# A change to a kernel

A Trainium2 kernel in raw Bass. Each change is traced through the code before it is run; then its result is given, and at the end why.

## The inputs

From the reference program:

~~~python
D_MODEL = 1024
BATCH = 1
SEQ = 256
DEPTH = 1
HEAD_DIM = 64
A_GROUPS = 4
A_WIDTH = A_GROUPS * HEAD_DIM
CHUNK = 128
B_HEADS = 6
B_WIDTH = B_HEADS * HEAD_DIM
DIL_PAIRS = ((128, 1), (512, 4), (2048, 16))
C_HEADS_PER_GROUP = 2
C_GROUPS = len(DIL_PAIRS)
C_HEADS = C_GROUPS * C_HEADS_PER_GROUP
C_WIDTH = C_HEADS * HEAD_DIM
C_DILATIONS = tuple(d for (w, d) in DIL_PAIRS for _ in range(C_HEADS_PER_GROUP))
N_OFFSETS = DIL_PAIRS[0][0] // DIL_PAIRS[0][1] + 1
MIX_WIDTH = A_WIDTH + B_WIDTH + C_WIDTH
IN_WIDTH = 2 * A_WIDTH + 3 * B_WIDTH + 3 * C_WIDTH
Q_BLOCK = 128
D_FF = 2816
CONV_WIDTH = 3
ROPE_THETA = 10000.0
EPS = 1e-6
N_MOD = 6
DEPTH_2 = 2
GRID_W = 64
N_HEADS = 16
N_KV_HEADS = 4
HEAD_DIM_2 = D_MODEL // N_HEADS
GROUP = N_HEADS // N_KV_HEADS
ATTN_QKV = N_HEADS * HEAD_DIM_2 + 2 * N_KV_HEADS * HEAD_DIM_2
GLA_HEADS = 4
GLA_DK = D_MODEL // 2 // GLA_HEADS
GLA_DV = D_MODEL // GLA_HEADS
GLA_QK = GLA_HEADS * GLA_DK
GLA_V = GLA_HEADS * GLA_DV
def setup_inputs(seed=0):
    out = dict(first_inputs(seed))
    for name, value in second_inputs(seed + 1).items():
        if name != "x":
            out[name + "_2"] = value
    return out
def setup_inputs(seed=0):
    import zlib
    import numpy as np
    out = dict(_drawn_inputs(seed))
    spreads = {}
    factors = {'g_sgu': 3.627,
     'conv_b': 2.971,
     'attn_q_norm_2': 8.0,
     'attn_k_norm_2': 6.744,
     'gla_b_gate_2': 3.091,
     'gla_out_norm_2': 3.114}
    for name, (base, spread) in spreads.items():
        noise = np.random.default_rng([zlib.crc32(name.encode()), seed]).standard_normal(out[name].shape)
        drawn = base * np.exp(spread * noise) if base else spread * noise
        out[name] = __import__('jax').numpy.asarray(drawn.astype(out[name].dtype))
    for name, factor in factors.items():
        out[name] = (out[name] * factor).astype(out[name].dtype)
    return out
~~~

## The kernel

This version passes the check below. Parts that the changes do not touch are left out, as marked.

~~~python
from contextlib import ExitStack
import numpy as np
import concourse.bass as bass
from concourse import mybir
ALU = mybir.AluOpType
ACT = mybir.ActivationFunctionType
AX = mybir.AxisListType
F32 = mybir.dt.float32
F32R = mybir.dt.float32r
P = 128
D = 1024
S = 256
KT = D // P
# ... lines 14 to 20 left out
CHUNK = KT * S
RAW_SLOTS = 4
SPLIT_SLOTS = 3
# ... lines 24 to 33 left out
FIRST_CHUNKS = 4
# ... lines 35 to 50 left out
ROWS = [
# ... lines 52 to 87 left out
    out["after"], out["twice"] = np.tile(k > q, (1, TT)), np.tile(1.0 + (k == q), (1, TT))
    out["scan_fwd"] = np.broadcast_to(t % P != 0, (P, S))
    out["scan_bwd"] = np.broadcast_to(t % P != P - 1, (P, S))
    inv = (f(10000.0) ** (-np.arange(0, HD, 2, dtype=f) / f(HD))).astype(f)
    out["inv_freq"] = (np.where(r % 32 < 16, -1.0, 1.0) * inv[16 * (r % 64 // 32) + r % 16])[:, None]
    out["eps"] = np.full((P, 1), EPS)
    out["one"] = np.ones((P, 1))
    return np.ascontiguousarray(np.concatenate([np.asarray(out[n], f) for n in CONST_W], 1))
def weight_stream():
# ... lines 97 to 103 stand in the diff
        s += [("out", n)] + [ada.pop(0) for _ in range(ADA_BESIDE_OUT[n])]
    s += [("gate", 0), ("val", 0)] + ada
    for i in range(1, FF_STEPS + 1):
        s += [("gate", i), ("val", i)] if i < FF_STEPS else []
        s += [("down", i - 1)]
    s += [("qkv", n) for n in range(6)]
    s += [("wo", n) for n in range(4)]
    for layer in range(2):
        if layer == 1:
            s += [("gla", n) for n in range(13)]
# ... lines 114 to 118 left out
STREAM = weight_stream()
LOAD_OF = {key: n for n, key in enumerate(STREAM)}
SPLITS = [key for key in STREAM if key[0] != "ada"]
SPLIT_OF = {key: n for n, key in enumerate(SPLITS)}
def schedule():
    ada = [("ada", p, q) for p in range(2, 6) for q in range(4)]
# ... lines 125 to 141 stand in the diff
                  ("win_c", 4), ("win_c", 5), ("win_d", 1), ("split", 1, 3), ("stick_c", 2), ("mod", 3),
                  ("win_d", 2), ("split", 1, 4), ("split", 1, 5), ("split", 1, 6), ("split", 1, 7)]}
    for n in range(FIRST_CHUNKS, 11):
        s.append(("in", n))
        s += [ada.pop(0) for _ in range(ADA_BESIDE[n])]
        s += extra.get(n, [])
    s.append(("gains", 1))
    for n in range(4):
        s += [("mod", 4)] if n == 3 else []
        s += [("project", "out", n)] + [ada.pop(0) for _ in range(ADA_BESIDE_OUT[n])]
    s += [("gains", 2), ("ada", 5, 0), ("root", 1), ("quarters", 1), ("ada", 5, 1), ("total", 1), ("ada", 5, 2),
          ("scaled", 1), ("ada", 5, 3)]
    for i in range(FF_STEPS + 1):
        s += [("ff_up", i)] if i < FF_STEPS else []
        s += [("mod", 5), ("gains", 3)] if i == 1 else []
# ... lines 157 to 172 left out
    for layer in range(2):
        i = 4 + 2 * layer
        if layer == 1:
            s += [("unscaled", 5)] + [("squares", 5, n) for n in range(4)]
            s += [("gla", 0), ("gla", 1, 0), ("quarters", 5), ("gla", 1, 1), ("total", 5)]
            s += [("gla_in", 0), ("gla_in", 1), ("gla", 2), ("gla_in", 2), ("logits", 0), ("gla", 3), ("gate", 0),
                  ("gla_in", 3), ("gla", 4), ("gate", 1), ("gla_in", 4), ("logits", 1), ("gla", 5),
                  ("keys", 0), ("r_cols", 5), ("gate", 2), ("gla_in", 5)]
            s += [("gla", 6), ("keys", 1), ("gate", 3), ("gla_in", 6), ("gla", 7), ("keys", 2), ("mix", 0),
                  ("gla_in", 7), ("keys", 3), ("gla", 8), ("mix", 1), ("gla_in", 8), ("gla", 9), ("gla_in", 9), ("mixed", 0),
                  ("mix", 2), ("mixed", 1), ("gla", 10), ("gla_in", 10), ("head_sum", 0), ("head_sum", 1),
                  ("head_root", 0), ("head_root", 1), ("mixed", 2), ("mix", 3), ("head_norm", 0), ("head_norm", 1)]
            s += [("silu", j) for j in range(4)] + [("gla", 11), ("gla_in", 11), ("mixed", 3), ("silu", 4), ("silu", 5)]
            s += [("head_gate", j) for j in range(4)] + [("split", 7, k) for k in range(4)]
            s += [("gla", 12), ("gla_in", 12), ("silu", 6), ("silu", 7), ("head_sum", 2), ("head_sum", 3),
# ... lines 188 to 190 left out
        s += [("unscaled", i)] + [("squares", i, n) for n in range(4)] + [("mlp_up", layer, 0), ("quarters", i)]
        s += [("mlp_up", layer, 1, 0), ("total", i), ("mlp_act", layer, 0), ("mlp_up", layer, 1, 1)]
        for n in range(1, MLP_STEPS + 1):
            s += [("mlp_up", layer, n)] if 1 < n < MLP_STEPS else []
# ... lines 195 to 204 left out
LAST_USE = {0: ("in", 10), 1: ("out", 3), 2: ("val", FF_STEPS - 1), 3: ("qkv", 5), 4: ("wo", 3),
            5: ("mlp_in", 0, MLP_STEPS - 1), 6: ("gla", 12), 7: ("gla_out", 3), 8: ("mlp_in", 1, MLP_STEPS - 1)}
FIRST_USE = {("out", 0), ("gate", 0), ("qkv", 0), ("mlp_in", 0, 0), ("mlp_in", 1, 0)}
USES = {"in": 0, "out": 1, "gate": 2, "val": 2, "qkv": 3, "gla": 6}
def build(nc, a, out, known):
    marks, banks, counts, sems = {}, {}, {}, {}
    ctx = ExitStack()
    with ctx:
# ... lines 213 to 218 left out
        def mark(name, *event, by=1):
            counts[name] = counts.get(name, 0) + by
            assert (name, *event) not in marks, (name, event)
            marks[(name, *event)] = (name, counts[name])
            return sem(name), by
# ... lines 224 to 226 left out
        def at(*event):
            name, value = (event[0], 1) if known is None else known[0][event]
            return sem(name), value
        raw = sb("raw", [P, RAW_SLOTS, CHUNK])
        w_hi = sb("w_hi", [P, SPLIT_SLOTS, CHUNK], F32R)
        w_lo = sb("w_lo", [P, SPLIT_SLOTS, CHUNK], F32R)
        const = sb("const", [P, CONST_COLS])
        rows = sb("rows", [P, len(ROWS), P])
        cols = sb("cols", [P, N_COLS])
        mod = sb("mod", [P, 48])
        gain = sb("gain", [P, 4, KT])
        c_rep = sb("c_rep", [P, KT, 32])
        ada = sb("ada", [P, 2, D])
# ... lines 240 to 247 left out
        arena = sb("arena", [P, 48 * S])
# ... lines 249 to 269 left out
        def evacuated(*job):
            name = "act_read" if known is not None and ("act_read", *job) in known[0] else "dve_read"
# ... lines 272 to 286 left out
        def bank(*job):
            return psum[0 if known is None else known[1][job]]
        u_t, v_tok, v_nrm = area(0, 2), area(2, 2), area(4, 2)
        bq_t, bk_t = area(6, 3), area(12, 3)
        vals = arena[:, 15 * S:21 * S].rearrange("p (t c) -> p t c", t=TT)
        cqk, cq_t, ck_t = area(21, 6), area(27, 3), area(33, 3)
        w_sp_r = arena[:, 0:2 * S].rearrange("p (g s) -> p g s", g=4)
        w_sp_t = arena[:, 46 * S:48 * S].rearrange("p (g s) -> p g s", g=4)
        angle = area(38, 6)
        b_sp_b = arena[:, 45 * S:46 * S].rearrange("p (m s) -> p m s", m=2)
        def tiles(idx, k):
            return (a_hi[:, k, :], a_lo[:, k, :]) if idx == 7 and k < 4 else (h_hi[:, k, :], h_lo[:, k, :])
        def stick(h):
            if h < 4:
                return arena[:, 21 * S + h * SP3:21 * S + (h + 1) * SP3]
            return work[:, 6 * (h - 4):6 * (h - 4) + 2, :].rearrange("p n s -> p (n s)")[:, 0:SP3]
        def win_p(h):
            return arena[:, 36 * S + h * SP3:36 * S + (h + 1) * SP3]
        def win_pt(h):
            return arena[:, 27 * S + h * SP3:27 * S + (h + 1) * SP3]
# ... lines 307 to 314 left out
        gv = arena[:, 14 * S:22 * S].rearrange("p (t c) -> p t c", t=TT)
# ... lines 316 to 319 left out
        g_last = ada[:, 1, :]
        w_gate = ada[:, 0, :].rearrange("p (n e) -> p n e", n=2)
        x_rows = work[:, :, :].rearrange("p n s -> p (n s)").rearrange("p (t c) -> p t c", t=TT)
        y_rows = raw[:, 0:2, 0:D]
# ... lines 324 to 326 left out
        def pair_small(t, first):
            o = 16 * (t % 2) + 4 * first
            return small[:, o:o + 4]
        def wview(buf, slot, kt):
            return buf[:, slot, :].rearrange("p (k c) -> p k c", k=kt)
        def chunk(buf, slot, key):
            if key == ("gla", 0):
                return wview(buf, slot, KT)[:, :, 0:P].rearrange("p k (g c) -> p k g c", g=4)
            return buf[:, slot, :]
        def chunk_raw(slot, key):
            if key == ("gla", 0):
                return wview(raw, slot, KT)[:, :, 0:32].rearrange("p k (g c) -> p k g c", g=1).broadcast_to([P, KT, 4, 32])
            return raw[:, slot, :]
        QK = 2 * 3 * S
        def banded(buf, slot):
            return buf[:, slot, 0:QK].rearrange("p (n g h i) -> p n g h i", g=2, h=2, i=16)
        def banded_raw(slot):
            return raw[:, slot, 0:QK].rearrange("p (n h g i) -> p n g h i", g=2, h=2, i=16)
# ... lines 345 to 350 stand in the diff
        @block.sync
        def _(sp):
            def column_chunk(w, c0, n=S):
                return w[:, c0:c0 + n].rearrange("(k p) c -> p k c", p=P)
            def row_chunk(w, r0):
                return w[r0:r0 + S, :].rearrange("(k p) c -> p k c", p=P)
            def sources(key):
                kind, n = key[0], key[-1]
                if kind == "ada" and key[1] < 2:
                    return [(0, column_chunk(a["w_ada"][0], key[1] * D + n * S))], KT
                if kind == "ada":
                    return [(0, row_chunk(a["w_ada"][0][:, key[1] * D:(key[1] + 1) * D], n * S))], 2
                if kind == "in":
                    c0 = IN_COLS[n]
                    if isinstance(c0, tuple):
                        return [(j * P, column_chunk(a["w_in"][0], c, P)) for j, c in enumerate(c0)], KT
                    return [(0, column_chunk(a["w_in"][0], c0))], KT
                if kind == "gla" and n == 0:
                    return [(0, column_chunk(a["gla_w_in_2"][0], GLA_IN - 32, 32))], KT
# ... lines 370 to 375 left out
                if kind == "qkv":
                    w = a["attn_w_qkv_2"][0]
                    if n == K_CHUNK or n == V_CHUNK:
                        return [(0, column_chunk(w, D + n * S))], KT
                    c0 = 2 * S * ((n - 2) // 2) + P * ((n - 2) % 2)
                    return [(P * j + HD * e, column_chunk(w, c0 + S * e + HD * j, HD)) for j in range(2) for e in range(2)], KT
                w, c0 = {
                    "out": lambda: (a["w_out"][0], n * S), "gate": lambda: (a["w_up"][0], n * S),
                    "val": lambda: (a["w_up"][0], D_FF + n * S),
                    "gla": lambda: (a["gla_w_in_2"][0], GLA[n] * S),
                    "mlp_in": lambda: (a["mlp_w_in_2"][key[1]], n * S),
                }[kind]()
                return [(0, column_chunk(w, c0))], KT
            def load_rows(j):
                at_row = 0
                for name, n in ROWS[j].items():
                    if name in ("q_norm", "k_norm"):
                        g = a[f"attn_{name}_2"]
                        for e in range(2):
                            sp.dma_start(rows[at_row:at_row + 1, j, e * HD:(e + 1) * HD], g)\
                                .then_inc(*mark(f"rows{j}_landed", name, e, by=16))
                    else:
                        if name == "b_gate":
                            v = a["gla_b_gate_2"][0]
                        elif name.startswith("conv_w"):
                            v = a["conv_w"][0, int(name[-1]):int(name[-1]) + 1]
                        else:
                            v = a[{"norm_mix": "norm_mix_2", "norm_mlp": "norm_mlp_2",
                                   "out_norm": "gla_out_norm_2"}.get(name, name)]
                        v = v.rearrange("(n p) -> n p", p=P) if len(v.shape) == 1 else \
                            v.rearrange("o (n p) -> (o n) p", p=P)
                        sp.dma_start(rows[at_row:at_row + n, j, :], v)\
                            .then_inc(*mark(f"rows{j}_landed", name, by=16))
                    at_row += n
            def load_const(part):
                o, n = CONST_PARTS[part]
                sp.dma_start(const[:, o:o + n], a["const"][:, o:o + n]).then_inc(*mark(f"{part}_landed", 0, by=16))
            def load_positions():
# ... lines 414 to 425 stand in the diff
                       LOAD_OF[("gate", 4)]: lambda: load_const("late_const")}
            load_rows(0)
            load_const("const")
            for n, key in enumerate(STREAM):
                if n in between:
                    between[n]()
                if n >= RAW_SLOTS:
                    old = STREAM[n - RAW_SLOTS]
                    if old[0] == "ada":
                        sp.wait_ge(*at("ada_added", *old[1:]))
                    else:
                        sp.wait_ge(*at("w_lo", SPLIT_OF[old]))
                slot = n % RAW_SLOTS
                if key[0] == "rows_in":
                    for j, (c0, cols_n, o) in enumerate(((IN_COLS[0], 3 * S, 0), (IN_COLS[FIRST_CHUNKS - 1], S, QK))):
                        dst = raw[:, slot, o:o + 2 * cols_n].rearrange("p (k c) -> p k c", k=2)
                        event = (n,) if j else (n, "part", j)
                        sp.dma_start(dst, row_chunk(a["w_in"][0][:, c0:c0 + cols_n], key[1] * S))\
                            .then_inc(*mark(f"raw_landed{slot}", *event, by=16))
                    continue
                if key[0] == "wo":
                    t, c0 = key[1] // 2, 512 * (key[1] % 2)
                    w = a["attn_w_o_2"][0][:, c0:c0 + 512].rearrange("(t e j p) c -> t e p j c", t=2, e=2, j=4)
                    for e in range(2):
                        event = (n,) if e else (n, "part", e)
                        sp.dma_start(wview(raw, slot, 4)[HD * e:HD * e + HD, :, :], w[t, e])\
                            .then_inc(*mark(f"raw_landed{slot}", *event, by=16))
                    continue
                parts, kt = sources(key)
                for j, (c0, src) in enumerate(parts):
                    dst = wview(raw, slot, kt)[:, :, c0:c0 + src.shape[2]]
                    event = (n,) if j == len(parts) - 1 else (n, "part", j)
                    sp.dma_start(dst, src).then_inc(*mark(f"raw_landed{slot}", *event, by=16))
            for t in range(TT):
                sp.wait_ge(*at("y_right", t))
                sp.dma_start(out[0, t * P:(t + 1) * P, 512:D], y_rows[:, t, 512:D])\
                    .then_inc(*mark("out_landed", t, by=16))
            sp.wait_ge(*at("out_landed", TT - 1))
            sp.wait_ge(*at("out_left_landed", TT - 1))
        @block.scalar
        def _(act):
            done = {"hi": 0}
            def weights_upto(n):
                while done["hi"] <= min(n, len(SPLITS) - 1):
                    m = done["hi"]
                    r = LOAD_OF[SPLITS[m]]
                    act.wait_ge(*landed(r))
# ... lines 473 to 481 stand in the diff
                        act.activation(chunk(w_hi, m % SPLIT_SLOTS, SPLITS[m]), chunk_raw(r % RAW_SLOTS, SPLITS[m]),
                                       ACT.Copy).then_inc(*mark("w_hi", m))
                    done["hi"] += 1
            def ahead(key):
                weights_upto(SPLIT_OF[key] + SPLIT_SLOTS - 1)
            def high(idx, k, src, func=ACT.Copy, **kw):
# ... lines 488 to 491 left out
                elif idx == 7 or idx == 8:
                    if k == 4 and idx == 7:
                        act.wait_ge(*at("chunk_used", SPLIT_OF[LAST_USE[6]]))
                    if k in (4, 6) and idx == 8:
                        act.wait_ge(*at("chunk_used", SPLIT_OF[("gla_out", k // 2)]))
                elif k == 0 and idx > 0:
                    act.wait_ge(*at("chunk_used", SPLIT_OF[LAST_USE[idx - 1]]))
                act.activation(tiles(idx, k)[0], src, func, **kw).then_inc(*mark("high", idx, k))
# ... lines 500 to 510 left out
            def quarters(i):
                act.wait_ge(*at("job", "quarter", i))
                n = 2 if i == 2 else 1
                act.activation(work[:, 0:n, :].rearrange("p n s -> p (n s)"), bank("quarter", i)[:, 0:n * S], ACT.Copy)\
                    .then_inc(*mark("act_read", "quarter", i))
            def sums():
                act.wait_ge(*at("job", "sum", 2))
                act.activation(rstd[:, :], bank("sum", 2)[:, 0:S], ACT.Ln, scale=1.0 / (32 * D), bias=cst("eps"))\
# ... lines 519 to 522 left out
                act.activation(spare[:, 0, :], spare[:, 1, :], ACT.Ln, scale=1.0 / (32 * D), bias=cst("eps"))\
# ... lines 524 to 527 left out
            def total(i):
                act.wait_ge(*at("job", "sum", i))
                act.activation(rstd[:, :], bank("sum", i)[:, 0:S], ACT.Ln, scale=1.0 / (32 * D), bias=cst("eps"))\
# ... lines 531 to 533 left out
            def copy(job, dst, func=ACT.Copy, **kw):
                act.wait_ge(*at("job", *job))
                act.activation(dst, bank(*job)[:, 0:S], func, **kw).then_inc(*mark("act_read", *job))
            def setup():
                act.dma_start(x_rows, a["x"][0].rearrange("(t p) c -> p t c", p=P)).then_inc(*mark("x_landed", 0, by=16))
# ... lines 539 to 542 left out
            def ada_sums(p, q):
                if q == 3:
                    act.wait_ge(*at("ada_added", p, 3))
                    if p > 1:
                        act.wait_ge(*(at("job", "mod", p - 2, 3) if p < 4 else at("job", "mod", p - 2)))
                    act.activation(ada[:, p % 2, 0:512], bank("ada", p)[:, :], ACT.Copy).then_inc(*mark("act_read", "ada", p))
            def part(p, q):
                act.wait_ge(*at("ada_added", p, q))
                act.activation(ada[:, p, q * S:q * S + S], bank("ada", p, q)[:, 0:S], ACT.Copy)\
                    .then_inc(*mark("act_read", "ada", p, q))
            def turn_x():
                for j in range(0, 4, 2):
                    act.wait_ge(*at("job", "x", j))
                    act.activation(x_t[:, 2 * j:2 * j + 2, :], bank("x", j)[:, :].rearrange("p (k s) -> p k s", k=2),
                                   ACT.Copy).then_inc(*mark("act_read", "x", j))
# ... lines 558 to 571 left out
            def first(q):
                act.wait_ge(*at("dve_read", "mod", 0, q))
                for k in (2 * q, 2 * q + 1):
                    act.wait_ge(*at("normed", 0, k))
                    high(0, k, y_t[:, k, :], ACT.Identity, bias=mod[:, k:k + 1])
            def scaled(i):
                for k in range(KT):
                    act.wait_ge(*at("normed", i, k))
                    high(SET_OF_NORM[i], k, y_t[:, k, :], ACT.Identity, bias=mod[:, 24 * i + k:24 * i + k + 1])
            def evict(n):
                act.wait_ge(*at("job", "in", n, 1))
                for m in range(2):
                    t = 2 * n + m
                    dst, scale = (cqk[:, t, :], 0.125 if t < 3 else 1.0) if n < 3 else (bq_t[:, t - 6, :], 0.125)
                    act.activation(dst, first_sum(n, m), ACT.Copy, scale=scale).then_inc(*mark("act_read", "in", n, m))
            def take_in(n):
                for m in range(2):
                    job = ("in", n, m)
                    t = 2 * n + m
                    if n == IN_U:
                        act.wait_ge(*at("job", "w_sp", 0))
# ... lines 593 to 613 left out
            def stick_a(h):
# ... lines 615 to 623 left out
            def win_a(h):
# ... lines 625 to 634 left out
            def win_c(h):
                act.wait_ge(*at("job", "win_t", h))
                act.activation(win_pt(h), bank("win_t", h)[:, 0:SP3], ACT.Copy).then_inc(*mark("act_read", "win_t", h))
            def project(kind, n):
                ahead((kind, n))
            def ff_up(i):
                if i == 1:
                    act.wait_ge(*at("ada_added", 5, 3))
# ... lines 643 to 665 left out
                for f in range(2):
                    act.wait_ge(*at("ff_product", i, f))
                    if i >= 2 and f == 0:
                        act.wait_ge(*at("chunk_used", SPLIT_OF[("down", i - 2)]))
# ... lines 670 to 732 left out
            def mlp_up(layer, i, m=0):
                if m == 0:
                    ahead(("mlp_in", layer, i))
                if (layer, i) == (0, 2):
                    act.wait_ge(*at("w_gate_zero", 0))
                    for h in range(4):
                        for j in range(2):
                            r = 32 * h + 16 * j
                            act.dma_start(w_gate[r:r + 16, j, h * P:h * P + P],
                                          a["gla_w_gate_up_2"][0, j][:, h * P:h * P + P])\
                                .then_inc(*mark("w_gate_landed", h, j, by=16))
                    act.dma_start(g_last, a["final_norm_2"].rearrange("(o n) -> o n", o=1).broadcast_to([P, D]))\
                        .then_inc(*mark("g_last_landed", 0, by=16))
            def mlp_act(layer, i):
                for f in range(2):
                    act.wait_ge(*at("dve_read", "mlp_in", layer, i, f))
                    if i >= 2 and f == 0:
                        act.wait_ge(*at("chunk_used", SPLIT_OF[("mlp_out", layer, i - 2)]))
                    act.activation(a_hi[:, 2 * (i % 2) + f, :], ff_g[:, f, :], ACT.Square)\
                        .then_inc(*mark("hidden_hi", "mlp_out", layer, i, f))
            def gla(n, m=0):
# ... lines 754 to 760 left out
            def silu(j):
                act.wait_ge(*at("dve_read", "gla", 9 + j // 2, j % 2))
# ... lines 763 to 780 left out
            def mix(h):
# ... lines 782 to 784 left out
                act.activation(pair[:, h % 2, :, :], bank("pair_fwd", h)[:, :].rearrange("p (t s) -> p t s", t=TT),
                               ACT.Copy).then_inc(*mark("act_read", "pair_fwd", h))
# ... lines 787 to 801 left out
            def down_rows(i):
                ahead(("mlp_out", 1, i))
            def finish():
                act.wait_ge(*at("w_lo", len(SPLITS) - 1))
                for t in range(TT):
# ... lines 807 to 814 left out
                    act.activation(small[:, 70 + t:71 + t], small[:, 66 + t:67 + t], ACT.Ln, scale=1.0 / D,
# ... lines 816 to 824 left out
                    act.dma_start(out[0, t * P:(t + 1) * P, 0:512], y_rows[:, t, 0:512])\
                        .then_inc(*mark("out_left_landed", t, by=16))
            steps = {"setup": setup, "ada": ada_sums, "turn_x": turn_x, "sines": sines, "root": root, "round": round_first, "part": part, "evict": evict, "first": first, "scaled": scaled,
                     "split": split, "silu": silu, "unscaled": unscaled,
                     "squares": squares, "quarters": quarters, "total": total, "in": take_in, "v_norm": v_norm,
                     "stick_a": stick_a, "stick_b": stick_b, "win_a": win_a, "win_b": win_b, "win_c": win_c,
                     "project": project, "heads_out": heads_out, "ff_up": ff_up, "down": down, "qkv": qkv, "q_a": q_a,
                     "sums": sums, "k_a": k_a, "k_b": k_b, "values": values, "q_scale": q_scale, "att_exps": att_exps, "att_b": att_b,
                     "att_y": att_y, "mlp_up": mlp_up, "mlp_act": mlp_act, "gla": gla, "gla_in": gla_in, "gate": gate, "mix": mix,
# ... lines 834 to 838 left out
        def _(dve):
            done = {"lo": 0}
            def weights_lo_upto(n):
                while done["lo"] <= min(n, len(SPLITS) - 1):
                    m = done["lo"]
                    key = SPLITS[m]
                    r = LOAD_OF[key]
                    dve.wait_ge(*landed(r))
                    dve.wait_ge(*at("w_hi", m))
                    if key[0] == "rows_in":
                        low, full, high = banded(w_lo, m % SPLIT_SLOTS), banded_raw(r % RAW_SLOTS), banded(w_hi, m % SPLIT_SLOTS)
                        for h in range(2):
                            dve.tensor_tensor(low[:, :, :, h, :], full[:, :, :, h, :], high[:, :, :, h, :].bitcast(F32),
                                              ALU.subtract).then_inc(*mark("w_lo_banded", m, h))
                        dve.tensor_tensor(w_lo[:, m % SPLIT_SLOTS, QK:CHUNK], raw[:, r % RAW_SLOTS, QK:CHUNK],
                                          w_hi[:, m % SPLIT_SLOTS, QK:CHUNK].bitcast(F32), ALU.subtract).then_inc(*mark("w_lo", m))
                    else:
                        dve.tensor_tensor(chunk(w_lo, m % SPLIT_SLOTS, key), chunk_raw(r % RAW_SLOTS, key),
                                          chunk(w_hi, m % SPLIT_SLOTS, key).bitcast(F32), ALU.subtract)\
                            .then_inc(*mark("w_lo", m))
                    done["lo"] += 1
# ... lines 860 to 866 stand in the diff
                ahead(("mlp_out", 1, i))
            def qkv(n, m=0):
                if n == 0:
                    dve.wait_ge(*at("late_const_landed", 0))
                if m == (1 if n == 3 else 0):
                    ahead(("qkv", n))
            def gla(n, m=0):
                if m == 0:
                    ahead(("gla", n))
            def mlp_up(layer, i, m=0):
                if m == 0:
                    ahead(("mlp_in", layer, i))
# ... lines 879 to 902 left out
            def heads_out(q, half):
                if half == 0:
                    ahead(("wo", q))
# ... lines 906 to 914 left out
            def columns(j):
                dve.wait_ge(*at("job", "rows", j))
                o = COL_AT[next(iter(ROWS[j]))]
                n = sum(ROWS[j].values())
                dve.tensor_copy(cols[:, o:o + n], bank("rows", j)[:, 0:n]).then_inc(*mark("dve_read", "rows", j))
                same(("cols", j), ("dve_read", "rows", j))
            def setup():
                columns(0)
            def turn_x():
# ... lines 924 to 929 left out
            def angles():
# ... lines 931 to 941 left out
                for j, part in enumerate(TWO_PI):
                    dve.wait_ge(*at("reduce", 3 + j))
                    dve.scalar_tensor_tensor(out=angle[:, 4, :], in0=angle[:, 5, :], scalar=-part,
# ... lines 945 to 954 left out
            def mask_w_sp():
                dve.wait_ge(*at("more_const_landed", 0))
                for g in range(4):
                    dve.wait_ge(*at("job", "w_sp", 0))
                    dve.tensor_tensor(w_sp_t[:, g, :], bank("w_sp", 0)[:, g * P:(g + 1) * P], cst("upto"), ALU.mult)\
                        .then_inc(*(mark("dve_read", "w_sp", 0) if g == 3 else mark("w_sp_masked", g)))
            def modulation(p, q=None):
                if q is not None:
                    dve.wait_ge(*at("job", "mod", p, q))
                    o = KT * p + 2 * q
                    groups = bank("mod", p, q)[:, 0:S:32].rearrange("p (b g) -> p b g", g=4)
                    dve.tensor_reduce(mod[:, o:o + 2], groups, AX.X, ALU.add).then_inc(*mark("mod_summed", p, q))
                    dve.wait_ge(*at("mod_summed", p, q))
                    dve.wait_ge(*at("cols", 1))
                    dve.tensor_tensor(mod[:, o:o + 2], mod[:, o:o + 2], col("b_ada", o, 2), ALU.add)\
                        .then_inc(*mark("dve_read", "mod", p, q))
                    return
                dve.wait_ge(*at("job", "mod", p))
                sums = mod[:, KT * p:KT * p + KT].rearrange("p (h b) -> p b h", h=2)
                bias = col("b_ada", KT * p, KT).rearrange("p (h b) -> p b h", h=2)
                groups = bank("mod", p)[:, 0:512:32].rearrange("p (b k h) -> p b h k", k=2, h=2)
                dve.tensor_reduce(sums, groups, AX.X, ALU.add).then_inc(*mark("mod_summed", p))
                dve.wait_ge(*at("mod_summed", p))
                dve.tensor_tensor(sums, sums, bias, ALU.add).then_inc(*mark("dve_read", "mod", p))
            def gains(n, q=0):
                if n == 0:
                    dve.wait_ge(*at("dve_read", "mod", 1, q))
                    k = slice(2 * q, 2 * q + 2)
                    dve.scalar_tensor_tensor(out=gain[:, 0, k], in0=mod[:, KT + 2 * q:KT + 2 * q + 2], scalar=1.0,
                                             in1=col("g_mix", 2 * q, 2), op0=ALU.add, op1=ALU.mult)\
                        .then_inc(*mark("gains", 0, q))
                elif n == 1:
                    dve.wait_ge(*at("dve_read", "mod", 2))
                    dve.tensor_scalar(gain[:, 2, :], mod[:, 16:24], 1.0, None, ALU.add).then_inc(*mark("gains", 1))
                elif n == 2:
                    dve.wait_ge(*at("dve_read", "mod", 4))
                    dve.scalar_tensor_tensor(out=gain[:, 1, :], in0=mod[:, 32:40], scalar=1.0,
                                             in1=col("g_ffn", 0, KT), op0=ALU.add, op1=ALU.mult)\
                        .then_inc(*mark("gains", 2))
                else:
                    dve.wait_ge(*at("dve_read", "mod", 5))
                    dve.tensor_scalar(gain[:, 3, :], mod[:, 40:48], 1.0, None, ALU.add).then_inc(*mark("gains", 3))
                    dve.wait_ge(*at("gains", 3))
            def normed(i, k):
                dve.scalar_tensor_tensor(out=y_t[:, k, :], in0=x_t[:, k, :], scalar=gain[:, i, k:k + 1],
                                         in1=rstd[:, :], op0=ALU.mult, op1=ALU.mult).then_inc(*mark("normed", i, k))
            def quarter_normed(i, q):
                dve.wait_ge(*at("rstd", i))
# ... lines 1003 to 1009 stand in the diff
                dve.scalar_tensor_tensor(out=h_lo[:, k, :], in0=y_t[:, k, :], scalar=mod[:, 24 * i + k:24 * i + k + 1],
                                         in1=h_hi[:, k, :].bitcast(F32), op0=ALU.add, op1=ALU.subtract)\
                    .then_inc(*mark("low", SET_OF_NORM[i], k))
            def first(q):
                for k in (2 * q, 2 * q + 1):
                    low_of_scaled(0, k)
            def scaled(i):
                dve.wait_ge(*at("rstd", i))
                dve.wait_ge(*at("gains", 2 * i))
                for k in range(KT + 1):
                    if k < KT:
                        normed(i, k)
                    if k > 0:
                        low_of_scaled(i, k - 1)
            def rope(n):
# ... lines 1025 to 1054 left out
            def gate_mix():
# ... lines 1056 to 1072 left out
            def stick_a(h):
# ... lines 1074 to 1086 left out
            def win_a(h):
# ... lines 1088 to 1128 left out
            def project(kind, n):
                i = NEXT_NORM[kind]
                ahead((kind, n), 2 if n >= 2 else 1)
                for m in range(2):
                    k = 2 * n + m
                    dve.wait_ge(*at("job", kind, n, m))
                    if kind == "out":
                        if k == 0:
                            dve.wait_ge(*at("gains", 1))
# ... lines 1138 to 1175 left out
            def mlp_act(layer, i):
                if (layer, i) == (0, 1):
                    dve.memset(ada[:, 0, :], 0.0).then_inc(*mark("w_gate_zero", 0))
# ... lines 1179 to 1215 left out
            def turn(dst, src, *event):
# ... lines 1217 to 1222 left out
                dve.stream_shuffle(swapped, src, SWAPPED).then_inc(*mark("turn_swapped", *event))
                dve.tensor_tensor(own, src, both("axial_cos"), ALU.mult).then_inc(*mark("turn_cos", *event))
# ... lines 1225 to 1330 left out
            def keys(h):
                dve.wait_ge(*at("decay", h, 1))
                dve.wait_ge(*at("dve_read", "gla", 4, 1))
# ... lines 1334 to 1373 left out
            def finish():
                dve.wait_ge(*at("g_last_landed", 0))
                for t in range(TT):
                    for half in range(2):
                        r = slice(512 * half, 512 * half + 512)
                        dve.wait_ge(*at("last_square", t, half))
                        if half == 0:
                            dve.tensor_scalar(small[:, 68 + t:69 + t], small[:, 64 + t:65 + t], 1.0 / D, EPS, ALU.mult, ALU.add)\
                                .then_inc(*mark("last_bias", t))
                        dve.tensor_tensor(weighted[:, t, r], sum_rows(t, half)[:, :], g_last[:, r], ALU.mult)\
                            .then_inc(*mark("weighted", t, half))
                    dve.wait_ge(*at("weighted", t, 1))
                    dve.wait_ge(*at("last_rstd", t))
# ... lines 1387 to 1393 stand in the diff
                     "project": project, "ff_up": ff_up, "mlp_act": mlp_act, "add_down": add_down, "q_b": q_b, "q_turn": q_turn,
                     "k_a": k_a, "k_b": k_b, "k_c": k_c, "att_a": att_a, "att_scale": att_scale,
                     "att_y": att_y, "gla_in": gla_in, "gate": gate, "keys": keys, "mix": mix,
                     "mixed": mixed, "head_norm": head_norm, "head_gate": head_gate, "down_rows": down_rows, "finish": finish}
            for step in schedule():
                if step[0] in steps:
                    steps[step[0]](*step[1:])
        @block.tensor
        def _(pe):
            seen = set()
            def operand(idx, k):
                if (idx, k) not in seen:
                    seen.add((idx, k))
                    pe.wait_ge(*at("low", idx, k))
# ... lines 1408 to 1413 stand in the diff
            def used(key, event):
                same(("chunk_used", SPLIT_OF[key]), event)
            def high_by_both(dst, high, both, start):
                pe.matmul(dst, high, both[0], start=start, stop=False, skip_group_check=True)
                return pe.matmul(dst, high, both[1], start=False, stop=False, skip_group_check=True)
            def both_by_high(dst, both, high, start):
# ... lines 1420 to 1423 left out
            def feature_tile(idx, key, m, midway=None):
                slot = weights(key)
                dst = take(pe, *key, m)[:, 0:S]
                for k in range(KT):
                    operand(idx, k)
                    high_by_both(dst, wview(w_hi, slot, KT)[:, k, m * P:m * P + P], (h_hi[:, k, :], h_lo[:, k, :]), k == 0)
                if midway is not None:
                    midway()
                low_weights(key)
                for k in range(KT):
                    ins = crossed(dst, wview(w_lo, slot, KT)[:, k, m * P:m * P + P], h_hi[:, k, :], k == KT - 1)
                ins.then_inc(*mark("job", *key, m))
            def token_tile(idx, key, t):
# ... lines 1437 to 1439 left out
                for k in range(KT):
                    operand(idx, k)
                    both_by_high(dst, (h_hi[:, k, rows_t], h_lo[:, k, rows_t]), wview(w_hi, slot, KT)[:, k, :], k == 0)
                low_weights(key)
                for k in range(KT):
                    ins = crossed(dst, h_hi[:, k, rows_t], wview(w_lo, slot, KT)[:, k, :], k == KT - 1)
                ins.then_inc(*mark("job", *key, t))
            def project_chunk(idx, key, tile=feature_tile, n=2):
                if key in FIRST_USE and tile is feature_tile and n == 2:
                    slot = weights(key)
                    dst = [take(pe, *key, m)[:, 0:S] for m in range(n)]
                    for k in range(KT):
                        operand(idx, k)
                        for m in range(n):
                            high_by_both(dst[m], wview(w_hi, slot, KT)[:, k, m * P:m * P + P],
                                         (h_hi[:, k, :], h_lo[:, k, :]), k == 0)
                    low_weights(key)
                    for m in range(n):
                        for k in range(KT):
                            ins = crossed(dst[m], wview(w_lo, slot, KT)[:, k, m * P:m * P + P], h_hi[:, k, :], k == KT - 1)
# ... lines 1460 to 1464 left out
            def turn_rows(j):
                n = sum(ROWS[j].values())
                last = list(ROWS[j])[-1]
                pe.wait_ge(*(at(f"rows{j}_landed", last, 1) if last == "k_norm" else at(f"rows{j}_landed", last)))
                pe.transpose(take(pe, "rows", j)[:, 0:n], rows[0:n, j, :], cst("ident")[0:n, 0:n])\
                    .then_inc(*mark("job", "rows", j))
# ... lines 1471 to 1473 left out
            def turn_x():
# ... lines 1475 to 1483 left out
            def turn_w_sp():
                pe.wait_ge(*at("w_sp_landed", 0))
                dst = take(pe, "w_sp", 0)
                for g in range(4):
                    ins = pe.transpose(dst[:, g * P:(g + 1) * P], w_sp_r[:, g, :], cst("ident"))
                ins.then_inc(*mark("job", "w_sp", 0))
            def ada_step(p, q):
                r = LOAD_OF[("ada", p, q)]
                dst = psum[ADA_BANK]
                if q == 0:
                    if ADA_BANK in ring["last"]:
                        pe.wait_ge(*evacuated(*ring["last"][ADA_BANK]))
                    ring["last"][ADA_BANK] = ("ada", p)
                    banks[("ada", p)] = ADA_BANK
                pe.wait_ge(*landed(r))
                src = wview(raw, r % RAW_SLOTS, 2)
                for kk in range(2):
                    for half in range(2):
                        g = 32 * (2 * kk + half)
                        ins = pe.matmul(dst[g:g + 32, :], c_rep[:, 2 * q + kk, :], src[:, kk, 512 * half:512 * half + 512],
# ... lines 1504 to 1510 stand in the diff
                else:
# ... lines 1512 to 1519 stand in the diff
                                        stop=(j == 1), skip_group_check=True)
                ins.then_inc(*mark("ada_added", p, q))
            def modulation(p, q=None):
                job = ("mod", p) if q is None else ("mod", p, q)
                pe.wait_ge(*at("act_read", "ada", *job[1:]))
                dst = take(pe, *job)
                first, n = (0, 4) if q is None else (q * S, 2)
# ... lines 1527 to 1538 stand in the diff
                        ring["last"][n] = ("in", n, 1)
                    for m in range(2):
                        high_by_both(first_sum(n, m), row_tile(w_hi, slot, j, n, m), (h_hi[:, k, :], h_lo[:, k, :]),
                                     k == 0 and m == 0)
            def rows_low(q, half):
                key = ("rows_in", q)
# ... lines 1545 to 1553 left out
                if half == 1:
                    if q < 3:
                        ins.then_inc(*mark("added", *key))
                    else:
                        ring["set"] = range(FIRST_CHUNKS - 1, ADA_BANK)
                    used(key, ("added", *key) if q < 3 else ("job", "in", FIRST_CHUNKS - 1, 1))
            def take_in(n):
                project_chunk(0, ("in", n), token_tile if n >= IN_V else feature_tile)
            def gate_mix():
                pe.wait_ge(*at("v_normed", 0))
                pe.wait_ge(*at("dve_read", "w_sp", 0))
# ... lines 1565 to 1572 left out
            def stick_a(h):
# ... lines 1574 to 1607 left out
            def win_a(h):
# ... lines 1609 to 1659 left out
            def mlp_up(layer, i, m=None):
# ... lines 1661 to 1756 left out
            def heads_out(q, half):
# ... lines 1758 to 1761 left out
                def high_part(o):
                    b = 4 + o // 2
                    first = q < 2 and half == 0 and o % 2 == 0
# ... lines 1765 to 1836 left out
            def r_cols(i):
                pe.wait_ge(*(at("rstd_both", 3) if i == 3 else at("rstd", i)))
                dst, src = take(pe, "r_cols", i), (rstd_x if i == 3 else rstd)
# ... lines 1840 to 1886 left out
            def gla(n, m=None):
# ... lines 1888 to 1890 left out
                    feature_tile(6, ("gla", n), m)
# ... lines 1892 to 1894 left out
                    project_chunk(6, ("gla", n), token_tile if 5 <= n < 9 else feature_tile)
            def logits(pair_of):
                if pair_of == 0:
                    pe.wait_ge(*at("w_gate_landed", 3, 1))
                    pe.wait_ge(*at("dve_read", "gla", 0, 0))
# ... lines 1900 to 1920 left out
            def mixed(h):
                pe.wait_ge(*at("paired", h))
                pe.wait_ge(*at("act_read", "gla", 8, 1))
# ... lines 1924 to 1968 left out
~~~

## The check

Each version is built for the chip and then run in the instruction-level simulator with its race detector on. The run must end, and the outputs must be finite and agree with the reference within bounds. A version can fail by a data race, a semaphore race, a deadlock, NaN or inf, wrong values, a read of memory that it has not written, or a refusal by the build. The simulator fills memory that was never written with NaN and refuses most reads of bytes that still belong to an earlier tile.

## Change 1, to the kernel above

~~~diff
--- before.py
+++ after.py
@@ -97,7 +97,7 @@
     ada = [("ada", p, q) for p in range(2, 6) for q in range(4)]
     s = []
     for q in range(4):
-        s += [("ada", 1, q), ("ada", 0, q), ("rows_in", q)]
+        s += [("ada", p, q) for p in (1, 0) if q < 2] + [("rows_in", q)]
     for n in range(FIRST_CHUNKS, 11):
         s += [("in", n)] + [ada.pop(0) for _ in range(ADA_BESIDE[n])]
     for n in range(4):
@@ -125,17 +125,17 @@
     s = [("setup",), ("turn_x",), ("root", 0), ("part", 1, 0), ("quarters", 0), ("rows", 1), ("mod", 1, 0), ("gains", 0, 0),
          ("total", 0), ("part", 0, 0), ("normed", 0, 0), ("mod", 0, 0), ("round", 0), ("first", 0), ("round_low", 0)]
     for q in range(1, 4):
-        s += [("part", 1, q), ("rows_high", q - 1, 0), ("part", 0, q), ("rows_high", q - 1, 1), ("mod", 1, q), ("gains", 0, q),
-              ("normed", 0, q), ("mod", 0, q), ("round", q), ("first", q), ("rows_low", q - 1, 0), ("rows_low", q - 1, 1),
+        s += [("part", 1, q), ("rows_high", q - 1, 0), ("part", 0, q), ("mod", 1, q), ("gains", 0, q), ("normed", 0, q),
+              ("rows_high", q - 1, 1, 0), ("mod", 0, q), ("rows_high", q - 1, 1, 1), ("round", q), ("first", q), ("rows_low", q - 1, 0), ("rows_low", q - 1, 1),
               ("round_low", q)]
         s += {1: [("angles",)], 2: [("sines",)], 3: [("round", 4), ("round_low", 4)]}[q]
     s += [("rows_high", 3, 0), ("rows_high", 3, 1), ("rows_low", 3, 0), ("rows_low", 3, 1),
           ("evict", 0), ("evict", 1), ("rope", 0), ("round", 5), ("evict", 2), ("evict", 3)]
-    extra = {4: [("rope", 1), ("rope", 2), ("w_sp",)],
-             5: [("rows", 2), ("rows", 3), ("rows", 4), ("win_a", 0), ("win_a", 1)],
+    extra = {4: [("rope", 1), ("rope", 2), ("w_sp",), ("rows", 2), ("rows", 3), ("rows", 4)],
+             5: [("win_a", 0), ("win_a", 1)],
              6: [("win_a", 2), ("win_a", 3), ("stick_a", 0), ("stick_a", 1)],
              7: [("win_a", 4), ("win_a", 5), ("v_norm",), ("stick_b", 0), ("stick_b", 1)],
-             8: [("gate_mix",), ("mod", 2), ("stick_a", 2), ("stick_a", 3)],
+             8: [("gate_mix",), ("mod", 2), ("low_in", 9), ("stick_a", 2), ("stick_a", 3)],
              9: [("stick_a", 4), ("stick_b", 2), ("win_b",), ("stick_b", 3), ("stick_a", 5)],
              10: [("stick_b", 4), ("stick_b", 5), ("win_c", 0), ("win_c", 1), ("split", 1, 0), ("split", 1, 1),
                   ("stick_c", 0), ("win_c", 2), ("win_c", 3), ("win_d", 0), ("stick_c", 1), ("split", 1, 2),
@@ -345,6 +345,9 @@
         def row_tile(buf, slot, j, n, m):
             o = j * 3 * S + n * S + m * P if n < 3 else QK + j * S + m * P
             return buf[:, slot, o:o + P]
+        def early_home(p, q):
+            o = 8 * (2 * (q - 2) + 1 - p) * S
+            return arena[:, o:o + CHUNK].rearrange("p (k c) -> p k c", k=KT)
         def landed(n):
             return at(f"raw_landed{n % RAW_SLOTS}", n)
         block = ctx.enter_context(nc.Block())
@@ -414,12 +417,18 @@
                 sp.dma_start(pos_i[:, :], a["positions"].broadcast_to([P, S])).then_inc(*mark("pos_landed", 0, by=16))
             def load_mixers():
                 load_const("more_const")
+                sp.wait_ge(*at("ada_added", 1, 2))
                 sp.dma_start(w_sp_r, a["w_sp"][0].rearrange("g t s -> t g s")).then_inc(*mark("w_sp_landed", 0, by=16))
             def load_b_sp():
                 for g in range(4):
                     sp.dma_start(b_sp_b[64 * (g % 2):64 * (g % 2) + 64, g // 2, :],
                                  a["b_sp"][0, g:g + 1, :].broadcast_to([64, P])).then_inc(*mark("b_sp_landed", g, by=16))
-            between = {LOAD_OF[("ada", 0, 0)]: lambda: load_rows(1), LOAD_OF[("rows_in", 0)]: load_positions,
+            def load_early(q):
+                for p in (1, 0):
+                    sp.dma_start(early_home(p, q), column_chunk(a["w_ada"][0], p * D + q * S))\
+                        .then_inc(*mark(f"early{p}{q}_landed", 0, by=16))
+            between = {LOAD_OF[("rows_in", 2)]: lambda: load_early(2), LOAD_OF[("rows_in", 3)]: lambda: load_early(3),
+                       LOAD_OF[("ada", 0, 0)]: lambda: load_rows(1), LOAD_OF[("ada", 0, 1)]: load_positions,
                        LOAD_OF[("in", 4)] + 1: load_mixers, LOAD_OF[("in", 5)]: lambda: load_rows(2),
                        LOAD_OF[("in", 5)] + 1: lambda: load_rows(3), LOAD_OF[("in", 5)] + 2: lambda: load_rows(4),
                        LOAD_OF[("in", 6)] + 1: load_b_sp,
@@ -473,9 +482,8 @@
                     if m >= SPLIT_SLOTS:
                         act.wait_ge(*at("chunk_used", m - SPLIT_SLOTS))
                     if SPLITS[m][0] == "rows_in":
-                        for h in range(2):
-                            act.activation(banded(w_hi, m % SPLIT_SLOTS)[:, :, :, h, :],
-                                           banded_raw(r % RAW_SLOTS)[:, :, :, h, :], ACT.Copy).then_inc(*mark("w_hi_banded", m, h))
+                        act.activation(banded(w_hi, m % SPLIT_SLOTS)[:, :, :, 0, :],
+                                       banded_raw(r % RAW_SLOTS)[:, :, :, 0, :], ACT.Copy).then_inc(*mark("w_hi_banded", m))
                         act.activation(w_hi[:, m % SPLIT_SLOTS, QK:CHUNK], raw[:, r % RAW_SLOTS, QK:CHUNK], ACT.Copy)\
                             .then_inc(*mark("w_hi", m))
                     else:
@@ -860,7 +868,10 @@
             def ahead(key, n=1):
                 weights_lo_upto(SPLIT_OF[key] + n)
             def take_in(n):
-                ahead(("in", n))
+                if n != 8:
+                    ahead(("in", n))
+            def low_in(n):
+                weights_lo_upto(SPLIT_OF[("in", n)])
             def down(*key):
                 ahead(key)
             def down_rows(i):
@@ -1003,7 +1014,16 @@
                 dve.wait_ge(*at("gains", i, q))
                 for k in (2 * q, 2 * q + 1):
                     normed(i, k)
+            def round_half(q):
+                r, m = LOAD_OF[("rows_in", q)], SPLIT_OF[("rows_in", q)]
+                dve.wait_ge(*landed(r))
+                if m >= SPLIT_SLOTS:
+                    dve.wait_ge(*at("chunk_used", m - SPLIT_SLOTS))
+                dve.tensor_copy(banded(w_hi, m % SPLIT_SLOTS)[:, :, :, 1, :], banded_raw(r % RAW_SLOTS)[:, :, :, 1, :])\
+                    .then_inc(*mark("w_hi_half", m))
             def round_low(n):
+                if n < FIRST_CHUNKS:
+                    dve.wait_ge(*at("w_hi_half", n))
                 weights_lo_upto(n)
             def low_of_scaled(i, k):
                 dve.wait_ge(*at("high", SET_OF_NORM[i], k))
@@ -1387,7 +1407,7 @@
                     dve.tensor_scalar(y_rows[:, t, 512:D], weighted[:, t, 512:D], small[:, 72 + t:73 + t], None, ALU.mult)\
                         .then_inc(*mark("y_right", t))
             steps = {"setup": setup, "rows": columns, "angles": angles, "w_sp": mask_w_sp, "in": take_in, "down": down, "qkv": qkv,
-                     "gla": gla, "mlp_up": mlp_up, "mod": modulation, "gains": gains, "normed": quarter_normed, "turn_x": turn_x, "round_low": round_low, "first": first, "scaled": scaled, "rope": rope,
+                     "gla": gla, "mlp_up": mlp_up, "mod": modulation, "gains": gains, "normed": quarter_normed, "turn_x": turn_x, "round": lambda n: round_half(n) if n < FIRST_CHUNKS else None, "round_low": round_low, "low_in": low_in, "first": first, "scaled": scaled, "rope": rope,
                      "v_norm": v_norm, "gate_mix": gate_mix, "stick_a": stick_a, "stick_b": stick_b,
                      "stick_c": stick_c, "win_a": win_a, "win_b": win_b, "win_d": win_d, "split": split,
                      "unscaled": unscaled, "sums": sums, "r_cols": r_cols, "rescale": rescale, "heads_out": heads_out,
@@ -1408,6 +1428,8 @@
             def weights(key):
                 n = SPLIT_OF[key]
                 pe.wait_ge(*at("w_hi", n))
+                if key[0] == "rows_in":
+                    pe.wait_ge(*at("w_hi_half", n))
                 return n % SPLIT_SLOTS
             def low_weights(key):
                 pe.wait_ge(*at("w_lo", SPLIT_OF[key]))
@@ -1504,7 +1526,7 @@
                                         start=(q == 0), stop=(q == 3), skip_group_check=True)
                 ins.then_inc(*mark("ada_added", p, q))
             def part(p, q):
-                r = LOAD_OF[("ada", p, q)]
+                r = None if q >= 2 else LOAD_OF[("ada", p, q)]
                 dst = psum[ADA_BANK]
                 if ADA_BANK in ring["last"]:
                     pe.wait_ge(*evacuated(*ring["last"][ADA_BANK]))
@@ -1512,8 +1534,8 @@
                     pe.wait_ge(*at("c_act", 0))
                 ring["last"][ADA_BANK] = ("ada", p, q)
                 banks[("ada", p, q)] = ADA_BANK
-                pe.wait_ge(*landed(r))
-                src = wview(raw, r % RAW_SLOTS, KT)
+                pe.wait_ge(*(at(f"early{p}{q}_landed", 0) if q >= 2 else landed(r)))
+                src = early_home(p, q) if q >= 2 else wview(raw, r % RAW_SLOTS, KT)
                 for j in range(2):
                     for g in range(4):
                         ins = pe.matmul(dst[32 * g:32 * g + 32, 0:S], c_rep[:, 4 * j + g, :], src[:, 4 * j + g, :], start=(j == 0),
@@ -1527,12 +1549,12 @@
                 for b in range(n):
                     ins = pe.transpose(dst[:, b * P:(b + 1) * P], ada[:, p % 2, first + b * P:first + (b + 1) * P], cst("ident"))
                 ins.then_inc(*mark("job", *job))
-            def rows_high(q, j):
+            def rows_high(q, j, half=None):
                 slot, k = weights(("rows_in", q)), 2 * q + j
                 if k == 0:
                     ring["set"] = range(FIRST_CHUNKS, ADA_BANK)
                 operand(0, k)
-                for n in range(FIRST_CHUNKS):
+                for n in range(FIRST_CHUNKS) if half is None else (2 * half, 2 * half + 1):
                     if k == 0:
                         if n in ring["last"]:
                             pe.wait_ge(*evacuated(*ring["last"][n]))
~~~

### Trace

1. The hunks, in order.
- `weight_stream`: only ("ada",1|0,q) for q<2 stay in STREAM.
- `schedule`: `rows_high(q-1,1)` becomes two halves placed around ("mod",0,q). Rows 2-4 move to extra[4], and `low_in` 9 is added in extra[8].
- `early_home`: four arena regions.
- SP: a wait before `w_sp_r`, `load_early` on semaphores `early{p}{q}_landed`, and `load_positions` moved.
- ScalarE: rounds only banded half 0 of `rows_in`.
- VectorE: `take_in(8)` skips its split. `low_in`, `round_half` and a wait in `round_low` are added, with the step table.
- TensorE: `weights` also waits for `w_hi_half`, `part` reads `early_home`, and `rows_high` takes a half.

2. Stream positions. 0 is ada(1,0), 1 is ada(0,0), 2 is rows_in 0, 3 is ada(1,1), 4 is ada(0,1), 5, 6 and 7 are rows_in 1, 2 and 3, and 8 is in 4. Four entries are gone, so from in 4 on every position drops by 4 = `RAW_SLOTS` and keeps its slot. Slots of later weights therefore do not change, nor does `y_rows` on raw slots 0-1. SPLITS excludes ada, so split indices are unchanged.

3. SP progress in the prologue. Position 4 waits ada_added(1,0), 5 waits ada_added(0,0), 6 waits w_lo(0), 7 waits ada_added(1,1), and 8 waits ada_added(0,1). `load_early(2)` is issued before the wait of position 6, and `load_early(3)` after it. Can TensorE need early data that hangs on itself? part(1,2) needs only ada_added(0,0) to have passed; part(1,3) needs w_lo(0), from `round_low` 0. Both are several steps earlier. Positions are now requested before position 4's wait, and `angles` comes in trip q=1. No cycle.

4. Early regions, with S=256 and CHUNK=2048=8S. (1,2): o=0, arena 0..8S. (0,2): 8S..16S. (1,3): 16S..24S. (0,3): 24S..32S. All lie in 48S and are disjoint. The view is `p (k c)`, k=8, c=256, which matches `column_chunk`. The dtype is the arena's default, as for raw, so the matmul operands keep their type. Each load has its own semaphore, so no two in-flight DMAs share a count.

5. Does another writer reach arena 0..32S before `part` has read it? `w_sp_r` is 0..2S, issued at position 9; `sp.wait_ge(*at("ada_added", 1, 2))` follows the matmuls that read 0..8S. `evict(0)` writes cqk from 21S, over (1,3), but waits ("job","in",0,1), which TensorE raises after part(1,3) and part(0,3). The Trainium skill's TensorE page states that matmuls start and complete in program order, so those reads are over. `evict(3)` writes bq_t at 6S..8S behind the same kind of wait. `rope` writes from 27S after the evictions. `angle` is 38S..44S, outside. Uses before the early loads: SP passed ada_added(0,0), which TensorE raises after its setup, x and quarter work. Arena views in omitted lines cannot be checked; every printed one is ordered.

6. The split rounding. For rows_in m, ScalarE writes h=0 of columns 0..QK=1536 and columns 1536..2048; VectorE writes h=1. The `banded` views slice to [128,24,2,16] on both sides, the shape the VectorE subtract already uses, and that subtract already writes an F32R tile. Together the writes cover the slot, and their bytes are disjoint.

7. Who waits for the VectorE half? TensorE: `weights` for rows_in waits w_hi(n) and w_hi_half(n). VectorE: `round_low(n)` waits `w_hi_half` before the subtract reads high, so the same-engine read-after-write has its semaphore. Trips: round 0, first 0, round_low 0; then q=1, 2, 3 in the same order. Each rows_in split is subtracted only in its own `round_low`. For n=4, "round" on VectorE gives None and `round_low` skips the wait, so no missing event is looked up.

8. Overwrite at m=3, slot 0: `round_half(3)` waits landed(7) and chunk_used(0), tied to ("added","rows_in",0), raised in `rows_low(0,1)` of trip q=1. That TensorE work follows w_lo(0), so VectorE's own older read is covered too. ScalarE at m=4 takes slot 1 after chunk_used(1), from trip q=2. The raw slot is refilled only after w_lo, which follows the half's read. Nothing stays open here.

9. `rows_high` with a half: half 0 gives n=(0,1), half 1 gives (2,3); the conditional covers the whole iterable, so None still gives 0..3. j=1 means k=2q+1, never 0, so no start flag or bank setup is lost. The ("mod",0,q) between them takes a bank of `range(FIRST_CHUNKS, ADA_BANK)`, not 0-3. Each chunk gets every k once. Mod 1 waits act_read of part(1,q), independent of rows_high.

10. Rows 2-4 in extra[4]. Let a be ADA_BESIDE[4], at an omitted line; in 5 is at 9+a. Row 4 is requested at 11+a, so SP must pass the waits of 9+a and 10+a. Does one need work after extra[4]? a=1: w_lo(2), w_lo(3). a=2: w_lo(3), w_lo(4), the latter from `round_low` 4. a=3: w_lo(4), ada_added(2,0), done by ("ada",2,0) before the extras. Larger a gives other adas beside in 4. a=0 would make `load_mixers` share a key with rows 2, impossible in the passing kernel. Closed for every a.

11. `low_in(9)`. VectorE splits in 9 after `gate_mix` and mod 2. TensorE first needs w_lo(in 9) in ("in",9), later. Can `mod` 2 depend on it? Its adas stand before in 9, so SP refills for them wait on entries at least four before that. ScalarE's `ahead` may wait for in 10, whose slot predecessor is in 9 only if ADA_BESIDE[9]=3; that list and the ScalarE `take_in` body are omitted. It stays a small residual. w_lo(in 9) waits w_hi(in 9), so slot reuse is protected as before. `take_in(9)` goes on to in 10.

12. Weighing. The riskiest new access is the early weights in the arena, later covered by `w_sp_r` and the evictions; the ada_added(1,2) wait and the job waits close it. The VectorE half is closed by `w_hi_half`. No fault follows from the printed lines; the residuals are an unseen arena view and a slot dependency around in 9. The forecast is a pass.

Verdict before the run: it passes the check (chance of passing: 79 in 100).

### Result

The version passed the check.

## Why change 1 passed

A near version failed with a semaphore race:

~~~text
SemaphoreRace: PE (I-4426) waits for semaphore $109 early_landed >= 16, which can be met by SP (I-70) (incremented it to 16) and also by SP (I-76) (incremented it to 64): on hardware the wait may pass after either.
~~~

From that version to this one:

~~~diff
--- before.py
+++ after.py
@@ -427,5 +427,5 @@
                 for p in (1, 0):
                     sp.dma_start(early_home(p, q), column_chunk(a["w_ada"][0], p * D + q * S))\
-                        .then_inc(*mark("early_landed", p, q, by=16))
+                        .then_inc(*mark(f"early{p}{q}_landed", 0, by=16))
             between = {LOAD_OF[("rows_in", 2)]: lambda: load_early(2), LOAD_OF[("rows_in", 3)]: lambda: load_early(3),
                        LOAD_OF[("ada", 0, 0)]: lambda: load_rows(1), LOAD_OF[("ada", 0, 1)]: load_positions,
@@ -1535,5 +1535,5 @@
                 ring["last"][ADA_BANK] = ("ada", p, q)
                 banks[("ada", p, q)] = ADA_BANK
-                pe.wait_ge(*(at("early_landed", p, q) if q >= 2 else landed(r)))
+                pe.wait_ge(*(at(f"early{p}{q}_landed", 0) if q >= 2 else landed(r)))
                 src = early_home(p, q) if q >= 2 else wview(raw, r % RAW_SLOTS, KT)
                 for j in range(2):
~~~

Four weight loads, (1,2), (0,2), (1,3) and (0,3), bypass the raw ring. They can be in flight together: no wait in the printed SP code makes one await another's completion. The easiest place to break is the count by which TensorE learns that its own block has landed.

The near version marked all four on `early_landed`, with thresholds 16, 32, 48 and 64. Its message says PE's wait for at least 16 can be met by SP (I-70), which brought it to 16, and also by SP (I-76), at 64. I-70 is likely the (1,2) load and I-76 the (0,3) load. The Trainium skill's DMA page gives the rule: a DMA's engines finish independently, so two DMAs in flight on one semaphore can fill each other's count, and one semaphore is needed per in-flight slot. `mark(f"early{p}{q}_landed", 0, by=16)` with `at(f"early{p}{q}_landed", 0)` gives each load its own count of 16.

The arena bytes hold too. The blocks start at 0, 8S, 16S and 24S and fill 0 to 32S. The later `w_sp_r` load into 0 to 2S stands behind `sp.wait_ge(*at("ada_added", 1, 2))`, after the matmuls that read block (1,2). A version without that wait was not run.

On a chip. No chip run of this version is shown, and a pass in the simulator leaves that open.

The trace in hindsight. Step 4 decided it: "Each load has its own semaphore, so no two in-flight DMAs share a count"; step 5 closed the arena reuse.

Step 5 is false in "`rope` writes from 27S after the evictions": the schedule puts `("rope", 0)` after `("evict", 1)` but before `("evict", 2)` and `("evict", 3)`.

Step 11 is too narrow in "only if ADA_BESIDE[9]=3": SP issues in order, so any value of 3 or more puts a wait on w_lo of in 9 at or before in 10.

Steps 5 and 11 rested on left-out lines: unprinted arena views, `ADA_BESIDE` and ScalarE's `take_in` tail. The pass settles both doubts in the simulator only; it names no value for them.

To carry over. When loads leave a slot ring and can be in flight together, check that no wait's count can be filled by a load that it does not count, and that each later writer of the borrowed bytes waits for their last reader.
